# A change to a kernel

A Trainium2 kernel in raw Bass. Each change is traced through the code before it is run; then its result is given, and at the end why.

## The inputs

From the reference program:

~~~python
D_MODEL = 1024
BATCH = 1
SEQ = 512
DEPTH = 1
HEAD_DIM = 64
LRU_WIDTH = D_MODEL // 2
LRU_BLOCKS = 8
LRU_BLOCK_DIM = LRU_WIDTH // LRU_BLOCKS
CONV_WIDTH = 4
LRU_C = 8.0
NSA_HEADS = D_MODEL // 128
NSA_KV_HEADS = 2
NSA_GROUP = NSA_HEADS // NSA_KV_HEADS
NSA_WIDTH = NSA_HEADS * HEAD_DIM
NSA_KV_WIDTH = NSA_KV_HEADS * HEAD_DIM
CMP_LEN = 32
CMP_STRIDE = 16
SLC_LEN = 64
N_SELECT = 16
WINDOW = 512
SLC_Q_CHUNK = 32
FOX_HEADS = D_MODEL // 128
FOX_WIDTH = FOX_HEADS * HEAD_DIM
Q_BLOCK = 128
D_MIX = LRU_WIDTH + NSA_WIDTH + FOX_WIDTH
IN_SPLITS = (LRU_WIDTH, LRU_WIDTH,
             NSA_WIDTH, NSA_KV_WIDTH, NSA_KV_WIDTH, NSA_KV_WIDTH, NSA_KV_WIDTH, NSA_KV_WIDTH, NSA_KV_WIDTH,
             3 * NSA_HEADS, NSA_WIDTH,
             FOX_WIDTH, FOX_WIDTH, FOX_WIDTH, FOX_HEADS, FOX_WIDTH)
D_IN = sum(IN_SPLITS)
IN_OFFSETS = tuple(int(o) for o in np.cumsum(IN_SPLITS)[:-1])
NORM_EPS = 1e-6
NEG_INF = -1e30
FORCE_SCORE = 1e9
def setup_inputs(seed: int = 0) -> dict:
    key = jax.random.key(seed)
    ks = jax.random.split(key, 22)
    f32 = jnp.float32
    def nrm(k, shape, scale):
        return jax.random.normal(k, shape, f32) * scale
    L = DEPTH
    a0 = jax.random.uniform(ks[10], (L, LRU_WIDTH), f32, 0.9, 0.999)
    return {
        'x': nrm(ks[0], (BATCH, SEQ, D_MODEL), 1.0),
        'norm_g': 1.0 + nrm(ks[1], (L, D_MODEL), 0.1),
        'w_in': nrm(ks[2], (L, D_MODEL, D_IN), D_MODEL ** -0.5),
        'w_out': nrm(ks[3], (L, D_MIX, D_MODEL), D_MIX ** -0.5),
        'conv_w': nrm(ks[4], (L, CONV_WIDTH, LRU_WIDTH), CONV_WIDTH ** -0.5),
        'conv_b': nrm(ks[5], (L, LRU_WIDTH), 0.02),
        'lru_wa': nrm(ks[6], (L, LRU_BLOCKS, LRU_BLOCK_DIM, LRU_BLOCK_DIM), LRU_BLOCK_DIM ** -0.5),
        'lru_ba': nrm(ks[7], (L, LRU_WIDTH), 0.1),
        'lru_wx': nrm(ks[8], (L, LRU_BLOCKS, LRU_BLOCK_DIM, LRU_BLOCK_DIM), LRU_BLOCK_DIM ** -0.5),
        'lru_bx': nrm(ks[9], (L, LRU_WIDTH), 0.1),
        'lru_lambda': jnp.log(a0) - jnp.log1p(-a0),
        'nsa_q_g': 1.0 + nrm(ks[11], (L, HEAD_DIM), 0.1),
        'nsa_k_g': 1.0 + nrm(ks[12], (L, 3, HEAD_DIM), 0.1),
        'cmp_pe_k': nrm(ks[13], (L, CMP_LEN, HEAD_DIM), 0.1),
        'cmp_pe_v': nrm(ks[14], (L, CMP_LEN, HEAD_DIM), 0.1),
        'cmp_wk': nrm(ks[15], (L, CMP_LEN, HEAD_DIM, HEAD_DIM), (CMP_LEN * HEAD_DIM) ** -0.5),
        'cmp_wv': nrm(ks[16], (L, CMP_LEN, HEAD_DIM, HEAD_DIM), (CMP_LEN * HEAD_DIM) ** -0.5),
        'nsa_gate_b': nrm(ks[17], (L, 3 * NSA_HEADS), 0.1),
        'fox_q_g': 1.0 + nrm(ks[18], (L, HEAD_DIM), 0.1),
        'fox_k_g': 1.0 + nrm(ks[19], (L, HEAD_DIM), 0.1),
        'fox_f_b': 2.0 + nrm(ks[20], (L, FOX_HEADS), 0.5),
    }
def setup_inputs(seed=0):
    import zlib
    import numpy as np
    out = dict(_drawn_inputs(seed))
    spreads = {}
    factors = {'conv_b': 3.551,
     'lru_ba': 8.0,
     'lru_bx': 8.0,
     'nsa_q_g': 8.0,
     'nsa_k_g': 8.0,
     'cmp_pe_k': 8.0,
     'cmp_pe_v': 3.499,
     'nsa_gate_b': 8.0,
     'fox_q_g': 5.491,
     'fox_k_g': 5.369}
    for name, (base, spread) in spreads.items():
        noise = np.random.default_rng([zlib.crc32(name.encode()), seed]).standard_normal(out[name].shape)
        drawn = base * np.exp(spread * noise) if base else spread * noise
        out[name] = jnp.asarray(drawn.astype(out[name].dtype))
    for name, factor in factors.items():
        out[name] = (out[name] * factor).astype(out[name].dtype)
    return out
~~~

## The kernel

This version passes the check below. Parts that the changes do not touch are left out, as marked.

~~~python
from contextlib import ExitStack
import numpy as np
import concourse.bass as bass
from concourse import mybir
F32 = mybir.dt.float32
F32R = mybir.dt.float32r
BF16 = mybir.dt.bfloat16
ACT = mybir.ActivationFunctionType
ALU = mybir.AluOpType
AX = mybir.AxisListType
P = 128
SEQ, D = 512, 1024
HD = 64
KT = D // P
NT = SEQ // P
LRU_T = 512 // P
HEADS = 8
KVH = 2
GROUP = HEADS // KVH
CMP_LEN, CMP_STRIDE = 32, 16
N_CMP = (SEQ - CMP_LEN) // CMP_STRIDE + 1
CMP_PAD = 32
CONV = 4
D_MIX = 1536
ET = D_MIX // P
EPS = 1e-6
NEG = -1e30
CHUNKS = ([("u", j) for j in range(4)] + [("kc", 0), ("vc", 0), ("ks", 0), ("kw", 0)]
          + [("nq", j) for j in range(4)] + [("vn", j) for j in range(3)] + [("zl", j) for j in range(4)]
          + [("fq", j) for j in range(4)] + [("fk", 0), ("vf", 0), ("vf", 1)] + [("fk", j) for j in range(1, 4)]
          + [("vf", 2), ("vf", 3)] + [("zn", j) for j in range(4)] + [("zf", j) for j in range(4)])
N_IN = len(CHUNKS)
N_STREAM = N_IN + ET
AT = {x: c for c, x in enumerate(CHUNKS)}
NORMED = [c for c, (kind, _) in enumerate(CHUNKS) if kind in ("ks", "kw", "nq", "fq", "fk")]
TOKEN_MAJOR = {"vn": 3, "vf": 2}
FG_W = HEADS + 3 * HEADS
VN_W = 2 * KVH * HD + FG_W
VN_P = VN_W // TOKEN_MAJOR["vn"]
NSA_END = AT["zl", 3] + 1
FOX_END = AT["zn", 3] + 1
RAW, HL = 3, 4
AHEAD = 3
T_LAG, V_LAG = 5, 7
VISITS = {0: (0,), 3: tuple(range(1, NT))}
TILES = (1, 2, 0, 0, 3, 1, 2, 3)
S_RING, P_RING, M_RING, R_RING = 4, 6, 8, 4
KEYS = 3 * P
PT_W = (NT - 1) * KEYS + NT * P
MIDDLE = 3
COLS = {"u": 0, "zl": 512, "nq": 1024, "kc": 1536, "vc": 1664, "ks": 1792, "vs": 1920, "kw": 2048, "vw": 2176,
        "gl": 2304, "zn": 2328, "fq": 2840, "fk": 3352, "vf": 3864, "fl": 4376, "zf": 4384}
CH = {}
_at = 0
for _n, _w in (("norm_g", KT), ("conv_w", CONV * LRU_T), ("conv_b", LRU_T), ("ba", LRU_T), ("bx", 2 * LRU_T),
               ("lam", LRU_T), ("nq_g", 1), ("kcmp_g", 1), ("ks_g", 1), ("kw_g", 1), ("fq_g", 1), ("fk_g", 1),
               ("fg_b", FG_W), ("pe_k", CMP_LEN // 2), ("pe_v", CMP_LEN // 2)):
    CH[_n] = _at
    _at += _w
CH_W = _at
IDENT, BLOCK, CAUSAL, CMPMASK, CONST_W = 0, P, 2 * P, 3 * P, 3 * P + NT * CMP_PAD
# ... lines 62 to 67 stand in the diff
X_PARTS = KT
QUARTER = P // NT
WARM_UP = 12
HALF = D // 2
GATES_AT = {("u", 2): 0, ("u", 3): 1, ("kc", 0): 3}
GAIN = {"ks": "ks_g", "kw": "kw_g", "nq": "nq_g", "fq": "fq_g", "fk": "fk_g"}
def program(nc, xT, x_tok, w_in, w_out, chan, const, lru_w, cmp_w, out):
    ctx = ExitStack()
    with ctx:
        def sem(name):
            return ctx.enter_context(nc.semaphore(name))
        def sb(name, shape, dt=F32, where=ctx):
            return where.enter_context(nc.sbuf_tensor(name, shape, dt))
        raw = sb("raw", [P, RAW, D])
        sb("wh_gap", [P, 16])
        wh = sb("wh", [P, HL, D], F32R)
        wl = sb("wl", [P, HL, D], F32R)
        cst = sb("cst", [P, CONST_W])
        chn = sb("chn", [P, CH_W])
        ident, block_mean = (cst[:, o:o + P] for o in (IDENT, BLOCK))
        mask_row = sb("mask_row", [P, SEQ])
        ones = mask_row[:, SEQ - P:]
        c_rows = sb("c_rows", [P, SEQ], F32R)
        log_f = c_rows[96:96 + HEADS, :].bitcast(F32)
        rstd_bc = sb("rstd_bc", [P, SEQ])
        rstd_col = sb("rstd_col", [P, NT])
        y_lru = sb("y_lru", [P, LRU_T, SEQ])
        gates = sb("gates", [P, NT, FG_W])
        qr = sb("qr", [P, 2, SEQ])
        sq = sb("sq", [P, SEQ])
        std = sb("std", [P, SEQ])
        work = sb("work", [P, SEQ])
        small = sb("small", [P, 8])
        eps1, eps64, one1, half_eps = small[:, 0:1], small[:, 1:2], small[:, 2:3], small[:, 3:5]
        csp = sb("csp", [P, 2, LRU_T])
        negmax = sb("negmax", [P, M_RING])
        rsum = sb("rsum", [P, R_RING, 2])
        rcp = sb("rcp", [P, R_RING, 2])
        k_cmp = sb("k_cmp", [HD, KVH, CMP_PAD])
        v_nsa = sb("v_nsa", [P, NT, VN_W])
        fg = v_nsa[:, :, VN_W - FG_W:]
        o_nsa = sb("o_nsa", [P, HEADS // 2, SEQ])
        k_cmp_parts = sb("k_cmp_parts", [P, KVH, 2, CMP_PAD], F32R)
        k_cmp_h, k_cmp_l = k_cmp_parts[:, :, 0, :], k_cmp_parts[:, :, 1, :]
        v_cmp = sb("v_cmp", [HD, KVH, CMP_PAD])
        v_blocks = sb("v_blocks", [P, KVH, GROUP * HD])
        cmp_stat = sb("cmp_stat", [P, 3, HEADS])
        with ExitStack() as v:
            xh = sb("xh", [P, KT, SEQ], F32R, v)
            xl = sb("xl", [P, KT, SEQ], F32R, v)
            with ExitStack() as m:
# ... lines 119 to 125 left out
                with ExitStack() as w:
                    u_pad, xc, tau, ig = ([None] * LRU_T for _ in range(4))
# ... lines 128 to 151 left out
            with ExitStack() as m:
                yh = sb("yh", [P, ET, SEQ], F32R, m)
                yl = sb("yl", [P, ET, SEQ], F32R, m)
        with ExitStack() as v:
            x_res = sb("x_res", [P, NT, D], F32, v)
            y_out = sb("y_out", [P, NT, D], F32, v)
        bank = [ctx.enter_context(nc.psum_tensor(f"bank{i}", [P, SEQ], F32)) for i in range(8)]
        PROJ = (bank[6], bank[0], bank[1])
        AUX_A, AUX_B, MEAN = bank[2], bank[3], bank[4]
        NORM_W = bank[5]
        SCORE = (bank[4], bank[5], bank[6], bank[0])
        PT = (bank[7], bank[1])
        PTB = len(PT)
        OUT = (bank[2], bank[3])
# ... lines 166 to 204 left out
        out_sum, out_ready, res_loaded, stored = sem("out_sum"), sem("out_ready"), sem("res_loaded"), sem("stored")
# ... lines 206 to 216 left out
        def proj_bank(unit):
            first = max(proj_units(c) for c in (0, NSA_END, FOX_END) if proj_units(c) <= unit)
            return PROJ[(unit - first) % len(PROJ)]
# ... lines 220 to 234 left out
        def half_of(s):
            return slice(s * HD, (s + 1) * HD)
        def const_rows(s):
            return slice((1 - s) * HD, (1 - s) * HD + 3)
        def query_and_ones(h):
            if h // 2 in Q_SLOT:
                return wl[:, Q_SLOT[h // 2] % HL, h % 2 * SEQ:(h % 2 + 1) * SEQ]
# ... lines 242 to 255 left out
        def wait_slot(eng, c):
            k = c - HL
# ... lines 258 to 268 left out
        def scores_of(u):
            group, h, b, _ = unit(u)
# ... lines 271 to 274 left out
        def low_query(u):
            group, h, _, _ = unit(u)
# ... lines 277 to 284 left out
        def out_of(w):
            group, i, _ = pairs[w]
# ... lines 287 to 323 left out
        def steps(first, last):
            return [(s, (lambda u: u if first <= u < last else None)) for s in range(first, last + V_LAG + PAIR_UNITS)]
        def values_step(first, last, s):
            w, r = divmod(s - V_LAG - PAIR_UNITS, PAIR_UNITS)
            return (w, VISITS[r]) if r in VISITS and first <= w * PAIR_UNITS < last else None
# ... lines 329 to 332 left out
        def _(sp):
            def load_w(c):
                if c >= N_STREAM:
                    return
                if c >= RAW:
                    sp.wait_ge(wl_ready, c - RAW + 1)
                src = (w_in[c] if c < N_IN else w_out[c - N_IN])[:, 0:width(c)]
                sp.dma_start(raw[:, c % RAW, 0:width(c)], src).then_inc(raw_loaded[c % RAW], 16)
            def stack(c):
                n = nth_normed(c)
                sp.wait_ge(h_ready, 2 * n + 2)
                sp.wait_ge(l_ready, n + 1)
                for s in range(2):
                    own, other = half_of(s), half_of(1 - s)
                    planes = key_planes(c, s)
                    for plane in planes[:1] if CHUNKS[c][0] == "fk" else planes:
                        sp.dma_start(plane[other, :].bitcast(F32), plane[own, :].bitcast(F32)).then_inc(stacked, 16)
            def place_queries(i):
                sp.wait_ge(h_ready, 2 * nth_normed(AT["fq", i]) + 2)
                if i == 0:
                    sp.wait_ge(cmp_prod, 2)
                elif i in Q_SLOT:
                    sp.wait_ge(fox_consts, 4)
                    sp.wait_ge(proj_done, proj_units(Q_SLOT[i] - HL + 1))
                else:
                    sp.wait_ge(s_ready, NSA_UNITS + PAIR_UNITS)
                for s in range(2):
                    own, other = half_of(s), half_of(1 - s)
                    dst = query_and_ones(2 * i + s)
                    sp.dma_start(dst[own, :].bitcast(F32), q_fox[own, 2 * i + s, :].bitcast(F32)).then_inc(q_placed[i], 16)
                    if i in Q_SLOT:
                        sp.dma_start(dst[other, :].bitcast(F32), q_first[other, s, :].bitcast(F32)).then_inc(q_placed[i], 16)
            def place_zeros():
                sp.wait_ge(cmp_prod, 2)
                sp.wait_ge(fox_consts, 4)
                for s in range(2):
                    other = half_of(1 - s)
                    sp.dma_start(kl_fox[other, s::2, :].bitcast(F32),
                                 q_first[other, s:s + 1, :].bitcast(F32).broadcast_to([HD, HEADS // 2, SEQ])
                                 ).then_inc(zeros_placed, 16)
            def place_c(i):
                sp.wait_ge(c_ready, 1)
                sp.wait_ge(zeros_placed, 32)
                for h in (2 * i, 2 * i + 1):
                    sp.dma_start(kl_fox[const_rows(h % 2), h, :].bitcast(F32),
                                 c_rows[h:h + 65:32, :].bitcast(F32)).then_inc(c_placed[i], 16)
            def pair_up(i):
                sp.wait_ge(proj_read, proj_units(AT["kc" if i == 0 else "vc", 0]) + 1)
                for g in range(KVH):
                    half = slice(g * HD, (g + 1) * HD)
                    sp.dma_start(kv_pair[0:HD, i, g, :], kv_cm[half, i, :]).then_inc(kv_shifted[i], 16)
                    sp.dma_start(kv_pair[HD:P, i, g, 0:SEQ - 1], kv_cm[half, i, 1:SEQ]).then_inc(kv_shifted[i], 16)
            for i in range(X_PARTS):
                part = slice(i * KT // X_PARTS, (i + 1) * KT // X_PARTS)
                sp.dma_start(x_raw[:, part, :], xT[:, part, :]).then_inc(x_loaded[i], 16)
            load_w(1)
            load_w(2)
            sp.dma_start(cst[:, :], const).then_inc(const_loaded, 16)
            load_w(3)
            sp.wait_ge(xl_ready, KT)
            sp.dma_start(lru_w_sb[:, :, :, :], lru_w).then_inc(lru_w_loaded, 16)
            sp.dma_start(cmp_w_sb[:, :, :, :], cmp_w).then_inc(cmp_w_loaded, 16)
            for c in range(4, N_STREAM + 6):
                if c == N_IN - 1:
                    place_c(0)
                load_w(c)
                if c == N_IN:
                    for i in range(1, HEADS // 2):
                        place_c(i)
                        place_queries(i)
                k = c - 5
                if 0 <= k < N_IN:
                    if CHUNKS[k][0] in ("kc", "vc"):
                        pair_up(0 if CHUNKS[k][0] == "kc" else 1)
                k = c - STACK_LAG
                if 0 <= k < N_IN and CHUNKS[k][0] in ("ks", "kw", "fk"):
                    stack(k)
                if k == AT["fq", 0]:
                    place_queries(0)
                if k == AT["vf", 3]:
                    place_zeros()
# ... lines 414 to 425 stand in the diff
            nc.gpsimd.memset(eps1, EPS)
            nc.gpsimd.memset(half_eps[:, 0:1], -0.5 * EPS)
            nc.gpsimd.memset(half_eps[:, 1:2], -32 * EPS)
            nc.gpsimd.memset(eps64, 64 * EPS)
            nc.gpsimd.memset(one1, 1.0).then_inc(small_consts, 1)
            nc.gpsimd.memset(ones, 1.0).then_inc(ones_ready, 1)
            nc.gpsimd.memset(mask_row[:, 0:SEQ - P], 0.0)
            nc.gpsimd.memset(tile_sel, 0.0).then_inc(sel_set, 1)
            pool.wait_ge(sel_set, 1)
            for t in range(NT):
                nc.gpsimd.memset(tile_sel[t * QUARTER:t * QUARTER + 1, t, :], 1.0).then_inc(sel_set, 1)
            pool.wait_ge(sel_set, NT + 1)
            nc.gpsimd.memset(k_cmp[:, :, :], 0.0)
            nc.gpsimd.memset(v_cmp[:, :, :], 0.0).then_inc(small_consts, 1)
            nc.gpsimd.memset(kv_pair[:, :, KVH, :], 0.0).then_inc(pe_placed, 1)
            pool.wait_ge(pe_placed, 1)
            pool.wait_ge(chan_loaded, 16)
            for i, name in enumerate(("pe_k", "pe_v")):
                nc.gpsimd.tensor_copy(kv_pair[:, i, KVH, 0:CMP_LEN:2],
                                      chn[:, CH[name]:CH[name] + CMP_LEN // 2]).then_inc(pe_placed, 1)
            pool.wait_ge(xl_ready, KT)
            pool.wait_ge(x_sq, len(VECTOR_SQUARES))
            pool.wait_ge(x_sq_act, len(ACT_SQUARES))
            for j in range(LRU_T):
                nc.gpsimd.memset(u_pad[j][:, 0:CONV - 1], 0.0).then_inc(pad_ready, 1)
            def scale_probs(first, last):
                for u in range(first, last):
                    group, h, b, t = unit(u)
                    q, n = u // 2, (t + 1) * P
                    pool.wait_ge(rcp_ready, q + 1)
                    p = probs_of(u, 0, n)
                    gate = gates[:, t, HEADS + 3 * h + b:HEADS + 3 * h + b + 1] if group == "nsa" else one1
                    nc.gpsimd.tensor_scalar(p, p, rcp[:, q % R_RING, u % 2:u % 2 + 1], gate,
                                            ALU.mult, ALU.mult).then_inc(p_scaled, 1)
            pool.wait_ge(gates_ready, 1)
            scale_probs(0, NSA_UNITS)
            scale_probs(NSA_UNITS, UNITS)
        @block.scalar
        def _(act):
            link = chain(lambda: act, "act_chain")
            def split_ahead(c):
                if c + AHEAD != AT["vn", 2]:
                    split(c + AHEAD)
            def split(c):
                if c >= N_STREAM:
                    return
                act.wait_ge(raw_loaded[c % RAW], 16 * (c // RAW + 1))
                wait_slot(act, c)
                act.activation(wh[:, c % HL, 0:width(c)], raw[:, c % RAW, 0:width(c)], ACT.Copy).then_inc(wh_ready, 1)
# ... lines 475 to 524 left out
            def norm_high(c):
                kind, j = CHUNKS[c]
                if c in NORMED:
# ... lines 528 to 531 left out
                    for s in range(2):
                        high, _ = operand_parts(c, s)
# ... lines 534 to 550 left out
            def read_tokens(c, first, last):
# ... lines 552 to 554 left out
                for t in range(first, last):
# ... lines 556 to 623 left out
            def attention(first, last):
                for s, inside in steps(first, last):
# ... lines 626 to 634 left out
                    if first > 0 and s == last + T_LAG:
# ... lines 636 to 647 left out
            act.activation(wh[:, 0, 0:HALF], raw[:, 0, 0:HALF], ACT.Copy).then_inc(wh_half, 1)
            high_x(1)
            act.wait_ge(raw_loaded[0], 16)
            act.activation(wh[:, 0, HALF:D], raw[:, 0, HALF:D], ACT.Copy).then_inc(wh_ready, 1)
# ... lines 652 to 667 left out
            for c in range(NSA_END):
# ... lines 669 to 686 left out
                if c == AT["vn", 0]:
                    norm_seeds(c - 1)
                    act.wait_ge(k_cmp_n, 1)
                    for half in (slice(0, HD), slice(HD, P)):
                        act.activation(k_cmp_h[half], k_cmp[:, :, :], ACT.Copy).then_inc(k_cmp_hr, 1)
# ... lines 692 to 713 left out
                    lru_sigmoids(1)
                if c + AHEAD == AT["vn", 1]:
                    split(AT["vn", 2])
                if c == AT["kc", 0]:
                    lru_sigmoids(2)
                if c == AT["vc", 0]:
                    lru_sigmoids(3)
                    lru_roots(range(LRU_T - 1))
                    lru_inverses((0, 1))
                if c >= 1:
                    norm_high(c - 1)
                if c == AT["nq", 0]:
                    act.wait_ge(cmp_evac, 1)
                    act.activation(k_cmp_sq[:, :, :], k_cmp[:, :, :], ACT.Square).then_inc(cmp_sq, 1)
                if c == AT["nq", 2]:
                    act.wait_ge(cmp_mean, 1)
                    rsqrt_seed(AUX_A[0:HD, 0:KVH * CMP_PAD].rearrange("p (g n) -> p g n", g=KVH), 1.0,
                               k_cmp_y[:, :, :], k_cmp_sq[:, :, :], k_cmp_w[:, :, :], HD).then_inc(cmp_std, 1)
            attention(0, NSA_UNITS)
            for c in range(NSA_END, FOX_END):
                norm_seeds(c - 1)
                if c < FOX_END - 1:
                    split(c + AHEAD)
                before(c)
                read_tokens(c, 0, MIDDLE)
                norm_high(c - 1)
                read_tokens(c, MIDDLE, NT)
                if c == AT["vf", 0]:
                    lru_roots((LRU_T - 1,))
                    lru_inverses((LRU_T - 1,))
                if c == AT["fk", 1]:
                    place_log()
                if c == AT["zn", 0]:
                    zeros_and_ones()
                if c == AT["vf", 3]:
                    zl_sigmoid(LRU_T - 1)
                if CHUNKS[c][0] == "zn" and c < FOX_END - 1:
                    z_gate(c)
            act.preload_act_table_set("natural_log_exp_and_others")
            attention(NSA_UNITS, UNITS)
            z_gate(FOX_END - 1)
            act.wait_ge(s_ready, UNITS)
            for c in range(FOX_END, N_IN):
                i = c - FIRST_Z
                older_high(i)
                split(c + AHEAD)
                z_gate(c)
                if i > 4:
                    fox_high(i - 1)
            fox_high(7)
            for e in range(ET):
                split(N_IN + e + AHEAD)
        @block.vector
        def _(dve):
            link = chain(lambda: dve, "dve_chain")
            def ch(name, j=0):
                return chn[:, CH[name] + j:CH[name] + j + 1]
            def evac(c):
                kind, j = CHUNKS[c]
                unit = proj_units(c)
                if c >= 1 and CHUNKS[c - 1][0] in TOKEN_MAJOR:
                    dve.wait_ge(proj_read, unit)
                dve.wait_ge(proj_done, unit + 1)
                if kind == "u":
                    dst = u_pad[j][:, CONV - 1:]
                elif kind == "zl":
                    dst = y_lru[:, j, :]
                elif kind in ("kc", "vc"):
                    dst = kv_cm[:, 0 if kind == "kc" else 1, :]
                elif kind in ("zn", "zf"):
                    i = c - FIRST_Z
                    dst = z_raw(i)
                    if i == 0:
                        dve.wait_ge(l_ready, len(NORMED))
                    elif 2 <= i < 4:
                        dve.wait_ge(y_ready, i - 1)
                    elif i == 4:
                        dve.wait_ge(pT_ready, UNITS)
                else:
                    n = nth_normed(c)
                    dst = qr[:, n % 2, :]
                    if n >= 2:
                        dve.wait_ge(l_ready, n - 1)
                dve.tensor_tensor(dst, proj_bank(unit)[:, :], rstd_bc[:, :], ALU.mult).then_inc(proj_read, 1)
            def before(c):
                kind, j = CHUNKS[c]
                if kind in TOKEN_MAJOR:
                    return
                evac(c)
                if kind == "u":
                    for k in range(1, CONV):
                        if k == 1:
                            dve.wait_ge(conv_first, j + 1)
                        ins = dve.scalar_tensor_tensor(xc[j][:, :], u_pad[j][:, k:k + SEQ],
                                                       ch("conv_w", k * LRU_T + j), xc[j][:, :], ALU.mult, ALU.add)
                        if k < CONV - 1:
                            link(ins)
                        else:
                            ins.then_inc(conv_done, 1)
            def split_low(c):
                if c >= N_STREAM:
                    return
                dve.wait_ge(wh_ready, c + 1)
                cols = slice(0, width(c))
                dve.tensor_tensor(wl[:, c % HL, cols], raw[:, c % RAW, cols], wh[:, c % HL, cols].bitcast(F32),
# ... lines 819 to 826 left out
            def norm(c):
                kind, j = CHUNKS[c]
                if c in NORMED:
# ... lines 830 to 832 left out
                    link(dve.scalar_tensor_tensor(std[:, :], work[:, :], 1.5, std[:, :], ALU.add, ALU.mult))
# ... lines 834 to 843 left out
            def gate_sums():
                dve.wait_ge(proj_read, proj_units(AT["vn", 2]))
                bias = chn[:, CH["fg_b"]:CH["fg_b"] + FG_W].unsqueeze(1).broadcast_to([P, NT, FG_W])
                dve.tensor_tensor(fg[:, :, :], fg, bias, ALU.add).then_inc(fg_sum, 1)
            def branch_gates():
                dve.wait_ge(fg_act, 1)
                link(dve.tensor_scalar(gates[:, :, HEADS:], gates[:, :, HEADS:], 1.0, None, ALU.add))
# ... lines 851 to 877 left out
            def lru_tail(j, half):
                t, h, g, d = tau[j][:, :], u_pad[j][:, 0:SEQ], ig[j][:, :], xc[j][:, :]
                if half == 0:
                    dve.wait_ge(lru_seed, j + 1)
                    dve.wait_ge(lru_ixs, j + 1)
                    link(dve.scalar_tensor_tensor(h, t, 1.0, d, ALU.add, ALU.mult))
# ... lines 884 to 887 left out
                dve.tensor_tensor_scan(h, t, g, 0.0, ALU.mult, ALU.add).then_inc(lru_h, 1)
            def lru_tails(c):
                for i, step in enumerate(TAIL_AT):
                    if step == c:
                        lru_tail(i // 2, i % 2)
            def cmp_out(i):
# ... lines 894 to 896 left out
                link(dve.tensor_tensor(pe_sum, early[:, KVH, 0:1], late[:, KVH, 1:2], ALU.add))
                dve.scalar_tensor_tensor((k_cmp if i == 0 else v_cmp)[:, :, 0:N_CMP], early[:, 0:KVH, 0:N_CMP], pe_sum,
                                         late[:, 0:KVH, 1:N_CMP + 1], ALU.add, ALU.add).then_inc(cmp_evac, 1)
# ... lines 900 to 911 left out
            def cmp_norm():
# ... lines 913 to 915 left out
                link(dve.scalar_tensor_tensor(ky, ks, 1.5, ky, ALU.add, ALU.mult))
                dve.scalar_tensor_tensor(kc, kc, ch("kcmp_g")[0:HD], ky, ALU.mult, ALU.mult).then_inc(k_cmp_n, 1)
            def cmp_low():
                dve.wait_ge(k_cmp_hr, 2)
                for half in (slice(0, HD), slice(HD, P)):
                    dve.tensor_tensor(k_cmp_l[half], k_cmp[:, :, :], k_cmp_h[0:HD].bitcast(F32),
                                      ALU.subtract).then_inc(k_cmp_ready, 1)
            def cmp_probs(t):
# ... lines 924 to 932 left out
                link(dve.tensor_tensor(p3, s4[:, :, 1, :], mask.unsqueeze(1).broadcast_to([P, HEADS, CMP_PAD]),
                                       ALU.add))
                link(dve.tensor_tensor(p3, p3, s4[:, :, 0, :], ALU.add))
# ... lines 936 to 949 left out
                link(dve.tensor_reduce(sm, p3, AX.X, ALU.add))
# ... lines 951 to 978 left out
            def older_low(i):
                for e in older_outputs(i):
                    dst, src = output_tile(e)
                    dve.wait_ge(yh_ready, split_outputs(e))
                    dve.tensor_tensor(dst(yl), src, dst(yh).bitcast(F32), ALU.subtract).then_inc(yl_ready, 1)
            def fox_low(i):
                dve.wait_ge(yh_ready, split_outputs(LRU_T + i))
                dve.tensor_tensor(yl[:, LRU_T + i, :], z_raw(i), yh[:, LRU_T + i, :].bitcast(F32),
                                  ALU.subtract).then_inc(yl_ready, 1)
            def finish_pair(w):
# ... lines 989 to 993 left out
                if group == "nsa":
                    if i == 0:
                        dve.wait_ge(cmp_o_read, NT)
                    dve.tensor_tensor(o_nsa[:, i, :], o, o_nsa[:, i, :], ALU.add).then_inc(pair_done, 1)
                else:
                    dve.tensor_copy(o_fox[:, i, :], o).then_inc(pair_done, 1)
            def attention(first, last):
                for s, inside in steps(first, last):
                    if inside(s) is not None:
# ... lines 1003 to 1007 left out
                        dve.tensor_tensor_reduce(scores, scores, mask_row[:, SEQ - n:], scale=-1.0, scalar=3.0e38,
                                                 op0=ALU.add, op1=ALU.min,
                                                 accum_out=negmax[:, s % M_RING:s % M_RING + 1])\
                           .then_inc(max_ready, 1)
                    if first > 0 and s == last + 1:
# ... lines 1013 to 1028 left out
                    if first == 0 and s == last + T_LAG:
                        split_low(NSA_END + 1)
                    if s == last + T_LAG:
                        split_low((NSA_END if first == 0 else FOX_END) - 1 + AHEAD)
                    v = values_step(first, last, s - 1)
# ... lines 1034 to 1042 left out
            dve.tensor_tensor(wl[:, 0, 0:HALF], raw[:, 0, 0:HALF], wh[:, 0, 0:HALF].bitcast(F32),
# ... lines 1044 to 1046 left out
            dve.tensor_tensor(wl[:, 0, HALF:D], raw[:, 0, HALF:D], wh[:, 0, HALF:D].bitcast(F32),
# ... lines 1048 to 1058 left out
            link(dve.tensor_tensor(csp[:, 0, :], csp[:, 0, :], csp[:, 1, :], ALU.add))
# ... lines 1060 to 1062 left out
            dve.scalar_tensor_tensor(rms, rms_w, 1.5, rms, ALU.add, ALU.mult).then_inc(rms_ready, 1)
# ... lines 1064 to 1097 left out
                    for j in range(LRU_T - 1):
                        scale_input(j)
                    lru_tails(c)
                    continue
                if c >= 1:
                    norm(c - 1)
                if c + AHEAD != AT["vn", 2]:
                    split_low(c + AHEAD)
                if c >= 1:
                    low_parts(c - 1)
                if c + AHEAD == AT["vn", 1]:
                    split_low(AT["vn", 2])
                if c == AT["nq", 3]:
                    cmp_norm()
                lru_tails(c)
            attention(0, NSA_UNITS)
            for c in range(NSA_END, FOX_END):
                before(c)
                norm(c - 1)
                low_parts(c - 1)
                if c == AT["fk", 0]:
                    gate_input(LRU_T - 1)
                if c == AT["vf", 1]:
                    scale_input(LRU_T - 1)
                lru_tails(c)
                if c == AT["vf", 3]:
                    zl_gate(LRU_T - 1)
                    lru_output(LRU_T - 1)
                if c == FIRST_Z + 1:
                    forget_gates()
                if c == FOX_END - 2:
                    split_low(c + AHEAD)
                if CHUNKS[c][0] == "zn" and c < FOX_END - 2:
                    z_times_o(c)
                if c < FOX_END - 2:
                    split_low(c + AHEAD)
            attention(NSA_UNITS, UNITS)
            dve.wait_ge(s_ready, UNITS)
            for c in range(FOX_END, N_IN):
                i = c - FIRST_Z
                evac(c)
                z_times_o(c - 1)
                older_low(i)
                split_low(c + AHEAD)
                if i > 4:
                    fox_low(i - 1)
            z_times_o(N_IN - 1)
            fox_low(7)
# ... lines 1146 to 1157 stand in the diff
                kind, j = CHUNKS[c]
                slot = c % HL
                if kind in TOKEN_MAJOR:
                    n = TOKEN_MAJOR[kind]
                    if j % n:
                        return
                    pe.wait_ge(wl_ready, c + n)
                    hi, lo = (w[:, slot:slot + n, 0:width(c)].rearrange("p s (k c) -> p k s c", k=KT) for w in (wh, wl))
                    for t in range(NT):
                        unit = proj_units(c) + t
                        wait_bank(pe, unit)
                        dst = proj_bank(unit)[:, 0:n * width(c) // KT].rearrange("p (s c) -> p s c", s=n)
                        toks = slice(t * P, (t + 1) * P)
                        for k in range(KT):
                            pe.matmul(dst, xh[:, k, toks], hi[:, k], start=(k == 0), stop=False)
                            pe.matmul(dst, xh[:, k, toks], lo[:, k], start=False, stop=False)
                            mm = pe.matmul(dst, xl[:, k, toks], hi[:, k], start=False, stop=(k == KT - 1))
                        mm.then_inc(proj_done, 1)
                        if t == 0:
                            head_mean(c - 1)
                    return
                unit = proj_units(c)
                wait_bank(pe, unit)
                dst = proj_bank(unit)[:, :]
                if c == 0:
                    first_chunk(dst)
                    return
                if c == 1:
                    second_chunk(dst)
                    return
                pe.wait_ge(wl_ready, c + 1)
                for k in range(KT):
                    if k == KT // 2 and c == AT["kc", 0]:
                        gates_of(2)
                    if k == KT // 2 + 1 and c - 1 in NORMED:
                        head_mean(c - 1)
                    if k == 2 and c == AT["zl", 0]:
                        cmp_scores(0)
                    if k == KT // 2 - 1 and c == AT["zl", 1]:
                        cmp_transpose(0)
                    hi, lo = wh[:, slot, k * P:(k + 1) * P], wl[:, slot, k * P:(k + 1) * P]
                    pe.matmul(dst, hi, xh[:, k, :], start=(k == 0), stop=False)
                    pe.matmul(dst, hi, xl[:, k, :], start=False, stop=False)
                    mm = pe.matmul(dst, lo, xh[:, k, :], start=False, stop=(k == KT - 1))
                mm.then_inc(proj_done, 1)
            def first_chunk(dst):
                hi, lo = ([w[:, 0, k * P:(k + 1) * P] for k in range(KT)] for w in (wh, wl))
                pe.wait_ge(wh_half, 1)
                for k in range(2):
# ... lines 1207 to 1213 left out
                for k in range(2, KT):
# ... lines 1215 to 1222 left out
                    mm = pe.matmul(dst, hi[k], xl[:, k, :], start=False, stop=(k == KT - 1))
                mm.then_inc(proj_done, 1)
            def second_chunk(dst):
                hi, lo = ([w[:, 1, k * P:(k + 1) * P] for k in range(KT)] for w in (wh, wl))
# ... lines 1227 to 1233 left out
                for k in range(3, KT):
# ... lines 1235 to 1240 left out
                    mm = pe.matmul(dst, lo[k], xh[:, k, :], start=False, stop=(k == KT - 1))
                mm.then_inc(proj_done, 1)
            def x_sums():
# ... lines 1244 to 1246 left out
                for k in range(KT):
                    for t in range(NT):
                        mm = pe.matmul(MEAN[t * QUARTER:(t + 1) * QUARTER, 0:P], ones[:, 0:QUARTER],
                                       x_square(k)[:, t * P:(t + 1) * P], start=(k == 0), stop=(k == KT - 1))
                mm.then_inc(x_sum, 1)
# ... lines 1252 to 1264 left out
            def gates_of(j):
# ... lines 1266 to 1270 left out
                for i in range(2):
                    for b in range(2):
                        own, dst = half_of(b), half_of(b if i == 0 else 1 - b)
                        mm = pe.matmul(gate_banks(j)[i][dst, :], lru_w_sb[own, i, j, :], xc[j][own, :],
                                       start=True, stop=True)
                mm.then_inc(lru_gates, 1)
            def compress(i):
# ... lines 1278 to 1280 left out
                for j in range(CMP_STRIDE // 2):
                    mm = pe.matmul(half_windows(i), cmp_w_sb[:, i, j, :], kv_pair[:, i, :, 2 * j::CMP_STRIDE],
                                   start=(j == 0), stop=(j == CMP_STRIDE // 2 - 1))
                mm.then_inc(cmp_prod, 1)
            def cmp_scores(t):
# ... lines 1286 to 1292 left out
                for h in range(HEADS):
                    dst = SCORE[t % 2][:, 2 * h * CMP_PAD:2 * (h + 1) * CMP_PAD].rearrange("p (i n) -> p i n", i=2)
                    mm = pe.matmul(dst, q_nsa[:, h, t * P:(t + 1) * P], k_cmp_parts[:, h // GROUP, :, :],
                                   start=True, stop=True)
                mm.then_inc(cmp_s, 1)
            def cmp_transpose(t):
# ... lines 1299 to 1303 left out
                for g in range(KVH):
                    mm = pe.transpose(PT[0][:, g * P:(g + 1) * P], qr[:, t % 2, g * P:(g + 1) * P], ident)
                mm.then_inc(cmp_pT, 1)
            def cmp_values(t):
# ... lines 1308 to 1312 left out
                for i in range(HEADS // 2):
                    g, r = divmod(i, GROUP // 2)
                    mm = pe.matmul(OUT[t % 2][:, i * P:(i + 1) * P], v_blocks[:, g, r * P:(r + 1) * P],
                                   std[:, g * P:(g + 1) * P], start=True, stop=True)
                mm.then_inc(cmp_o, 1)
            def unit_scores(u):
                group, h, _, t = unit(u)
# ... lines 1320 to 1338 left out
            def unit_transpose(u):
# ... lines 1340 to 1342 left out
                for j in range(unit(u)[3] + 1):
                    cols = slice(j * P, (j + 1) * P)
                    mm = pe.transpose(PT[u % PTB][:, cols], probs_of(u, j * P, (j + 1) * P), ident)
                mm.then_inc(pT_ready, 1)
            def pair_values(w, tiles):
# ... lines 1348 to 1357 left out
                for j in tiles:
                    for side in range(2):
                        weights = pT[:, w % 2, side, 0:NT * KEYS].rearrange("p (t k) -> p t k", t=NT)
                        moving = weights[:, j:NT, j * P:(j + 1) * P] if j < NT - 1 else pT[:, w % 2, side, PT_W - P:PT_W]
                        mm = pe.matmul(OUT[o % 2][half_of(side), j * P:SEQ], values_of(w, side)[:, j, :], moving,
                                       start=(b != 2 and j == 0), stop=(b != 1 and j == NT - 1))
                    mm.then_inc(av_done, 1)
            def attention(first, last):
                for s, inside in steps(first, last):
# ... lines 1367 to 1374 left out
                    v = values_step(first, last, s)
# ... lines 1376 to 1380 left out
            for c in range(NSA_END):
# ... lines 1382 to 1388 left out
                    compress(1)
                    pe.wait_ge(cmp_sq, 1)
                    pe.matmul(AUX_A[0:HD, 0:KVH * CMP_PAD], block_mean[0:HD, 0:HD],
                              k_cmp_sq[:, :, :].rearrange("p g n -> p (g n)"), start=True, stop=True)\
                        .then_inc(cmp_mean, 1)
                if c == AT["nq", 3]:
                    pe.wait_ge(cmp_evac, 2)
                    for g in range(KVH):
                        mm = pe.transpose(AUX_B[0:CMP_PAD, g * HD:(g + 1) * HD], v_cmp[:, g, :], ident[0:HD, 0:HD])
                    mm.then_inc(v_cmp_T, 1)
                if CHUNKS[c][0] == "zl":
                    t = CHUNKS[c][1]
                    if t == 1:
                        cmp_values(0)
                    if t > 0:
                        cmp_transpose(t)
                    if t < NT - 1:
                        cmp_scores(t + 1)
                    if 0 < t < NT - 1:
                        cmp_values(t)
            attention(0, NSA_UNITS)
            for c in range(NSA_END, FOX_END):
                if c == NSA_END + 2:
                    wait_pT(pe, NSA_UNITS - 1)
                if c > NSA_END:
                    project(c)
                if c == AT["fk", 0]:
                    wait_pT(pe, NSA_UNITS - 2)
                    pe.wait_ge(log_ready, 1)
                    pe.wait_ge(gates_ready, 1)
                    pe.transpose(PT[0][:, 0:P], gates[:, :, :].rearrange("p t c -> p (t c)"), ident).then_inc(log_T, 1)
            pe.wait_ge(l_ready, len(NORMED))
            pe.wait_ge(stacked, 16 * stack_copies(len(NORMED)))
            pe.wait_ge(normed, len(NORMED))
            attention(NSA_UNITS, UNITS)
            for c in range(FOX_END, N_IN):
                if c == FOX_END + 2:
                    wait_pT(pe, UNITS - 1)
                if c > FOX_END:
                    project(c)
            for e in range(ET):
                c = N_IN + e
                pe.wait_ge(wl_ready, c + 1)
                pe.wait_ge(yl_ready, split_outputs(e))
                for n, t in enumerate(OUT_ORDER):
                    if e == 0 and t == 1:
                        pe.wait_ge(pair_done, HEADS)
                    if e == 0 and t == 0:
                        pe.wait_ge(proj_read, proj_units(N_IN) - 1)
# ... lines 1438 to 1449 stand in the diff
                    mm.then_inc(w_used, 1)
def pack(x, norm_g, w_in, w_out, conv_w, conv_b, lru_wa, lru_ba, lru_wx, lru_bx, lru_lambda, nsa_q_g, nsa_k_g,
         cmp_pe_k, cmp_pe_v, cmp_wk, cmp_wv, nsa_gate_b, fox_q_g, fox_k_g, fox_f_b):
    f = np.float32
    w = w_in[0]
    chunks = np.zeros((N_IN, P, KT, P), f)
    for c, (kind, j) in enumerate(CHUNKS):
        if kind == "vn":
            cols = np.concatenate([w[:, COLS[x]:COLS[x] + n]
                                   for x, n in (("vs", P), ("vw", P), ("fl", HEADS), ("gl", 3 * HEADS))], axis=1)
            cols = cols[:, j * VN_P:(j + 1) * VN_P].reshape(KT, P, VN_P).transpose(1, 0, 2)
            chunks[c].reshape(P, D)[:, 0:KT * VN_P] = cols.reshape(P, KT * VN_P)
            continue
        o = COLS[kind] + j * P
        chunks[c] = w[:, o:o + P].reshape(KT, P, P).transpose(1, 0, 2)
    chan = np.zeros((P, CH_W), f)
    def put(name, a):
        a = np.asarray(a)
        chan[0:a.shape[0], CH[name]:CH[name] + a.shape[1]] = a
    put("norm_g", norm_g[0].reshape(KT, P).T)
    put("conv_w", conv_w[0].reshape(CONV * LRU_T, P).T)
    for name, a in (("conv_b", conv_b), ("ba", lru_ba), ("lam", lru_lambda)):
        put(name, a[0].reshape(LRU_T, P).T)
    put("bx", np.tile(lru_bx[0].reshape(2 * LRU_T, HD).T, (2, 1)))
    for name, a in (("nq_g", nsa_q_g[0]), ("kcmp_g", nsa_k_g[0, 0]), ("ks_g", nsa_k_g[0, 1]), ("kw_g", nsa_k_g[0, 2]),
                    ("fq_g", fox_q_g[0]), ("fk_g", fox_k_g[0])):
        put(name, np.concatenate([a, a])[:, None])
    put("fg_b", np.tile(np.concatenate([fox_f_b[0], nsa_gate_b[0]]), (P, 1)))
    for name, a in (("pe_k", cmp_pe_k), ("pe_v", cmp_pe_v)):
        put(name, a[0].reshape(CMP_LEN // 2, 2, HD).transpose(1, 2, 0).reshape(P, CMP_LEN // 2))
    lru = np.stack([a[0].reshape(LRU_T, 2, HD, HD).transpose(1, 2, 0, 3).reshape(P, LRU_T, HD)
                    for a in (lru_wa, lru_wx)], axis=1)
    cmp = np.stack([a[0].reshape(2, CMP_STRIDE // 2, 2, HD, HD).transpose(2, 3, 1, 0, 4)
                    .reshape(P, CMP_STRIDE // 2, 2 * HD) for a in (cmp_wk, cmp_wv)], axis=1)
    return {
        "xT": x[0].T.reshape(KT, P, SEQ).transpose(1, 0, 2),
        "x_tok": x[0].reshape(NT, P, D).transpose(1, 0, 2),
        "w_in": chunks.reshape(N_IN, P, D),
        "w_out": w_out[0].reshape(ET, P, D),
        "chan": chan, "const": constants(), "lru_w": lru, "cmp_w": cmp,
    }
def constants():
    c = np.zeros((P, CONST_W), np.float32)
    i = np.arange(P)
    c[:, IDENT:IDENT + P] = np.eye(P)
    c[:, BLOCK:BLOCK + P] = (i[:, None] // HD == i[None, :] // HD) / HD
    c[:, CAUSAL:CAUSAL + P] = np.where(i[None, :] > i[:, None], NEG, 0.0)
    n = np.arange(CMP_PAD)
    for t in range(NT):
# ... lines 1499 to 1515 left out
~~~

## The check

Each version is built for the chip and then run in the instruction-level simulator with its race detector on. The run must end, and the outputs must be finite and agree with the reference within bounds. A version can fail by a data race, a semaphore race, a deadlock, NaN or inf, wrong values, a read of memory that it has not written, or a refusal by the build. The simulator fills memory that was never written with NaN and refuses most reads of bytes that still belong to an earlier tile. The race detector takes semaphore waits and drains, with what follows from them, as order. Queue order serves between TensorE's matmuls and transposes, except in the row-tile case below; on another engine it does not order a compute instruction's write after an earlier compute instruction's read, whatever the distance. It also counts as data races, when nothing orders them, two engines on one PSUM bank and 32-partition quadrant, reads included; two matmuls from different row tiles of one tiling mode into one bank and quadrant; and two Pool instructions in which different Q7 cores both read or both write the same 16 partitions, the cores being counted from each operand's start partition. A wait on an engine's compute instruction covers its earlier compute instructions. Most reads of SBUF or PSUM bytes last written under another tensor's name are refused, padding included.

## Change 1, to the kernel above

~~~diff
--- before.py
+++ after.py
@@ -62,6 +62,9 @@
 FIRST_Z = AT["zn", 0]
 TAIL_AT = (AT["ks", 0], AT["kw", 0], AT["nq", 0], AT["nq", 1], AT["nq", 2], AT["vn", 0], AT["vf", 2], AT["vf", 2])
 OUT_ORDER = (2, 1, 0, 3)
+OUT_HALVES = [(t, half) for t in OUT_ORDER for half in range(2)]
+OUT_PIECES = ([(t, half, slice(half * 512, (half + 1) * 512)) for t, half in OUT_HALVES[:-1]]
+              + [OUT_HALVES[-1] + (slice(first, first + 256),) for first in (512, 768)])
 Q_SLOT = {1: N_IN - 2, 2: N_IN - 1}
 STACK_LAG = 6
 ACT_SQUARES, VECTOR_SQUARES = (0, 1, 2, 3, 4, 5), (6, 7)
@@ -414,12 +417,10 @@
                 if c == N_IN + 4:
                     sp.wait_ge(proj_done, proj_units(N_IN))
                     sp.dma_start(x_res[:, :, :], x_tok).then_inc(res_loaded, 16)
-            for n, t in enumerate(OUT_ORDER):
-                for half in range(2):
-                    cols = slice(half * 512, (half + 1) * 512)
-                    sp.wait_ge(out_ready, 2 * n + half + 1)
-                    sp.dma_start(out[t * P:(t + 1) * P, cols], y_out[:, t, cols]).then_inc(stored, 16)
-            sp.wait_ge(stored, 16 * 2 * NT)
+            for i, (t, _, cols) in enumerate(OUT_PIECES):
+                sp.wait_ge(out_ready, i + 1)
+                sp.dma_start(out[t * P:(t + 1) * P, cols], y_out[:, t, cols]).then_inc(stored, 16)
+            sp.wait_ge(stored, 16 * len(OUT_PIECES))
         @block.gpsimd
         def _(pool):
             nc.gpsimd.memset(v_blocks[:, :, :], 0.0).then_inc(zeros_ready, 1)
@@ -1146,12 +1147,10 @@
             for e in range(ET):
                 split_low(N_IN + e + AHEAD)
             dve.wait_ge(res_loaded, 16)
-            for n, t in enumerate(OUT_ORDER):
-                for half in range(2):
-                    dve.wait_ge(out_sum, 2 * n + half + 1)
-                    cols = slice(half * 512, (half + 1) * 512)
-                    dve.tensor_tensor(y_out[:, t, cols], bank[2 * t + half][:, :], x_res[:, t, cols],
-                                      ALU.add).then_inc(out_ready, 1)
+            for i, (t, half, cols) in enumerate(OUT_PIECES):
+                dve.wait_ge(out_sum, i + 1)
+                dve.tensor_tensor(y_out[:, t, cols], bank[2 * t + half][:, cols.start - 512 * half:cols.stop - 512 * half],
+                                  x_res[:, t, cols], ALU.add).then_inc(out_ready, 1)
         @block.tensor
         def _(pe):
             def project(c):
@@ -1438,12 +1437,13 @@
                     if e == 0 and t == 3:
                         pe.wait_ge(proj_read, proj_units(N_IN))
                     toks = slice(t * P, (t + 1) * P)
-                    for half in range(2):
-                        dst = bank[2 * t + half][:, :]
-                        cols = slice(half * 512, (half + 1) * 512)
+                    pieces = OUT_PIECES if e == ET - 1 else [x + (slice(x[1] * 512, (x[1] + 1) * 512),) for x in OUT_HALVES]
+                    for _, half, cols in (x for x in pieces if x[0] == t):
+                        dst = bank[2 * t + half][:, cols.start - 512 * half:cols.stop - 512 * half]
                         pe.matmul(dst, yh[:, e, toks], wh[:, c % HL, cols], start=(e == 0), stop=False)
                         pe.matmul(dst, yh[:, e, toks], wl[:, c % HL, cols], start=False, stop=False)
-                        mm = pe.matmul(dst, yl[:, e, toks], wh[:, c % HL, cols], start=False, stop=(e == ET - 1))
+                        mm = pe.matmul(dst, yl[:, e, toks], wh[:, c % HL, cols], start=False,
+                                       stop=(e == ET - 1 and cols.stop == (half + 1) * 512))
                         if e == ET - 1:
                             mm.then_inc(out_sum, 1)
                 if e < ET - 1:
~~~

### Trace

1. The diff, hunk by hunk.
- Hunk 1 adds `OUT_HALVES` (8 pairs of token tile and half) and `OUT_PIECES` (the first 7 pairs at 512 columns, the last pair cut into two slices of 256 columns).
- Hunk 2 (SP): the stores of `y_out` to `out` run over `OUT_PIECES`; it touches `out_ready`, `stored` and the final wait count.
- Hunk 3 (DVE): the residual adds run over `OUT_PIECES`; it touches `out_sum`, `out_ready`, `bank[2 * t + half]` in column slices, `x_res` and `y_out`.
- Hunk 4 (PE): for `e == ET - 1` the output matmuls run over `OUT_PIECES`; it touches the `dst` slices, the `stop` flag and the number of `out_sum` increments.

2. The lists by hand. `OUT_ORDER = (2, 1, 0, 3)` gives `OUT_HALVES` = (2,0), (2,1), (1,0), (1,1), (0,0), (0,1), (3,0), (3,1). The pieces, with bank `2 * t + half`:
- i=0: t=2, columns 0:512, bank 4; i=1: t=2, 512:1024, bank 5.
- i=2, 3: t=1, banks 2, 3; i=4, 5: t=0, banks 0, 1.
- i=6: t=3, half 0, 0:512, bank 6.
- i=7: t=3, half 1, 512:768, bank 7, bank columns 512−512=0 to 768−512=256.
- i=8: t=3, half 1, 768:1024, bank 7, bank columns 256 to 512.
`OUT_HALVES[-1] + (slice(...),)` is a tuple of three, so every unpacking has three items. `len(OUT_PIECES)` is 9. Pieces 7 and 8 share `bank[7]`, a `[P, SEQ]` fp32 tensor, 2048 bytes per partition, one whole bank over all four quadrants.

3. PE, trips e=0 to 10 (`ET` = 1536/128 = 12). `pieces` is built from `OUT_HALVES` with `slice(x[1] * 512, (x[1] + 1) * 512)`. For e=0, t=2: half 0 gives `dst = bank[4][:, 0:512]`, half 1 gives `bank[5][:, 512-512:1024-512]`, the whole bank. These are the old operands. `start=(e == 0)` falls on the first matmul into each whole bank; `stop` is false since `e != 11`. The `w_used` increment stays on the last `mm` of each e below 11. The waits on `wl_ready`, `yl_ready`, `pair_done` and `proj_read` stand outside the changed lines and are all kept.

4. PE, trip e=11, c = `N_IN + 11`. The filter `x[0] == t` gives two pieces for t=2, 1, 0 and three for t=3. Each piece ends with `mm.then_inc(out_sum, 1)`, so `out_sum` counts 1 to 9 in the order i=0 to 8. The Trainium skill, in "TensorE: Matmul & The Clock Gate", states that matmuls start and end in program order, so `out_sum >= i + 1` means that piece i is complete. For piece 7 the operands are `dst = bank[7][:, 0:256]`, stationary `yh[:, 11, 384:512]`, moving `wh[:, c % HL, 512:768]`: 128 by 256, inside one bank, read from SBUF bytes that the old code read as 512:1024. Those bytes are covered by `pe.wait_ge(wl_ready, c + 1)` and `pe.wait_ge(yl_ready, split_outputs(e))`.

5. Does the split disturb the accumulation? No matmul at e=11 has `start=True`, so no written-bit of bank 7 is cleared; the bits were set on all 512 columns at e=0, and both halves add onto the sums of e=0 to 10. The `stop` flag: piece 7 has `cols.stop` = 768 against `(1 + 1) * 512` = 1024, so false; piece 8 has 1024, so true; pieces 0 to 6 have `cols.stop == (half + 1) * 512`, true as before. The group in bank 7 is therefore still open when `out_sum` reaches 8. The Trainium skill, in "PSUM — Partial Sum Buffer", states that the last-matmul flag has no observable effect and that a synchronised read in the middle of a group is allowed by the hardware. The sums themselves are complete per column range.

6. Counts. PE raises `out_sum` 9 times, DVE waits for 1 to 9 and raises `out_ready` 9 times, SP waits for 1 to 9 and issues 9 DMAs, each adding 16 to `stored`; the last wait is `16 * len(OUT_PIECES)` = 144 = 9 × 16. Each of `out_sum` and `out_ready` has one incrementing engine in the printed lines, and `stored` is waited on only at its full total. Every wait can be met, and by one set of increments only.

7. DVE against PE, trips i=0 to 6. Trip 0: `dve.wait_ge(out_sum, 1)`, then a read of `bank[4]` while PE goes on to bank 5 and later banks. Trip 3 waits for 4 and reads bank 3; PE is then in banks 0, 1, 6 or 7. Trip 6 waits for 7 and reads bank 6, while PE writes bank 7. In each case the wait covers the last matmul ever issued into that bank, so reader and writer are on different banks.

8. DVE against PE, trip i=7. `dve.wait_ge(out_sum, 8)` passes when the third matmul of piece 7 completes. DVE then reads `bank[7][:, 0:256]` on partitions 0 to 127. PE's next instructions are the three matmuls of piece 8 into `bank[7][:, 256:512]`, also on partitions 0 to 127. Is there a wait between them? Inside `for _, half, cols in (x for x in pieces if x[0] == t)` there is no `pe.wait_ge` at all; PE never waits on `out_ready` in this loop. In the other direction, DVE waits only for 8, and the increment to 9 sits on the last matmul of piece 8. So the DVE read of trip 7 is ordered neither before nor after the three writes of piece 8. The bytes are disjoint: 0 to 1024 against 1024 to 2048 of the partition's bank. The same PSUM page states that two engines on one bank and quadrant collide even at different columns, and that the guard has to be by bank and quadrant, not by address. The check counts two engines on one PSUM bank and quadrant as a data race. All four quadrants of bank 7 are shared here, and the missing order is structural, present on every schedule.

9. Trip i=8. `dve.wait_ge(out_sum, 9)` covers all matmuls, so the read of `bank[7][:, 256:512]` is clean. Its neighbour on DVE, trip 7, writes `y_out[:, 3, 512:768]`, and trip 8 writes `y_out[:, 3, 768:1024]`: disjoint, with no read of the other's output. Each add has one PSUM input and one SBUF input, shapes 128 by 256 on all three operands; `x_res` is covered by `dve.wait_ge(res_loaded, 16)`.

10. SP stores. Trip 7 waits `out_ready >= 8` and moves `y_out[:, 3, 512:768]` to `out[384:512, 512:768]`; trip 8 waits for 9 and moves columns 768:1024. The nine destinations are disjoint and cover 512 by 1024 fully. DVE's trip 8 writes bytes that the DMA of trip 7 does not read. No new buffer is allocated, so no space sum is needed.

11. Weighing. Counts agree (step 6), values accumulate properly (step 5), operands are legal (steps 4, 9, 10). One fault stands: in step 8 the DVE read of `bank[7][:, 0:256]` after `out_sum >= 8` is unordered against the PE matmuls into `bank[7][:, 256:512]`. A complaint about reading a group that has not been stopped is possible at the same point, but no printed line supports it, and it ranks below a conflict that exists on every schedule. The forecast is a data race, a PSUM bank conflict on bank 7 between VectorE and TensorE.

Verdict before the run: it fails with a data race (chance of passing: 4 in 100).

### Result

The version failed with a data race.

~~~text
PsumBankConflict: PSUM bank conflict (core 0): DVE READ(bank7) and the earlier PE WRITE(bank7) both use PSUM bank 7, partitions 0-31, and nothing orders them: the earlier instruction is PE instruction #2030 and engine DVE is only synchronized with PE instructions through #2027.
Prior Instruction I-5476 :  PE Matmult out=[dt.float32@bank7_set+256:[[512, 128], [1, 256]]] in=[dt.float32r@wh_set+2816:[[4096, 128], [1, 256]], dt.float32r@yl_set+6016:[[6144, 128], [1, 128]]] start_tensor_calc=False stop_tensor_calc=True tile_size=(128, 128) tile_position=(0, 0)  update:S[out_sum]++1
Current Instruction I-2839 : DVE TensorTensor wait:S[out_sum]>=8 out=[dt.float32@y_out_set+3584:[[4096, 128], [1, 256]]] in=[dt.float32@bank7_set:[[512, 128], [1, 256]], dt.float32@x_res_set+3584:[[4096, 128], [1, 256]]] op=AluOpType.add  update:S[out_ready]++1
~~~

## Trying a fix

Step 8 found this: the DVE add waiting `out_sum>=8` reads `bank7` columns 0:256, while PE #2030 writes columns 256:512, synchronized only through #2027. The DVE wait must cover both pieces; all eight banks hold sums, leaving none for piece 8.

~~~diff
--- before.py
+++ after.py
@@ -1149,5 +1149,5 @@
             dve.wait_ge(res_loaded, 16)
             for i, (t, half, cols) in enumerate(OUT_PIECES):
-                dve.wait_ge(out_sum, i + 1)
+                dve.wait_ge(out_sum, max(n + 1 for n, x in enumerate(OUT_PIECES) if x[:2] == (t, half)))
                 dve.tensor_tensor(y_out[:, t, cols], bank[2 * t + half][:, cols.start - 512 * half:cols.stop - 512 * half],
                                   x_res[:, t, cols], ALU.add).then_inc(out_ready, 1)
~~~

The wait becomes 9 for both pieces of bank 7 and stays 1 to 7 for the others, so each add follows its bank's last matmul. Counts stay at 9, and the two adds and stores remain split. The open risk is the stop flag covering only columns 256:512, but `pair_values` already stops on the last columns before its whole output is read. That makes a second fault unlikely. Chance of passing: 93 in 100.

The patched version passed the check.

The pass confirms the wait for 9 on both pieces of bank 7, with nine adds and nine stores; it was not run on a chip. The patch cures the fault with no surplus order, but gives up overlapping piece 7's add with piece 8's matmuls. A PE wait for `out_ready` to reach 8 before piece 8 would order the same accesses the other way, but the add of piece 7 would then read bank 7 while its group is still open. The PE split and the eighth increment now serve no separate wait, so PE could return to whole halves, with both waits for 9 lowered to 8. The forecast's `pair_values` comparison rests partly on left-out lines of `finish_pair` and `out_of`.

## Why change 1 failed

The rule: two engines on one PSUM bank and quadrant need an order even at disjoint columns. It comes from the check's statement. In the original kernel the same form of wait was safe because each increment sat on the last matmul into a whole bank.

A chip would be harmed where the read and the writes overlap in time: the PSUM page reports a collision error and mostly wrong read data.

The trace in hindsight. Step 8 decided the case, and the run bore it out. Step 6 limited its single-incrementer claim to the printed lines. The doubt in step 11, a complaint about reading a group not yet stopped, was not what the run reported. It stays untested: the patched version reads bank 7 only after the last matmul, which carries `stop`, though over columns 256:512 only. The patched version keeps the split matmuls of steps 4 and 5, the 256-column adds and the wait for 9 of step 9, and the nine stores of step 10, and it passes; of the DVE waits in step 6 only the wait for 8 has become one for 9.

To carry over. When a change splits a matmul output into column pieces inside one PSUM bank so that evacuation starts earlier, check that every later matmul into that bank and quadrant, not only those writing the reader's own columns, is ordered against the read: either the reader's wait covers it, or it waits for the reader.
